# Filler matrix products on the TensorE around the router tail and the start of the expert block

A Trainium2 kernel in raw Bass, reviewed for correctness before it was run.

## The reference

~~~python
import math
import jax, jax.numpy as jnp
from jax import lax
import numpy as np
D_MODEL = 1024
BATCH = 1
SEQ = 512
DEPTH = 1
CHUNK = 64
N_META = 16
D_CONV = D_MODEL // 4
CONV_WIDTH = 31
N_Q_HEADS = 8
N_KV_HEADS = 2
HEAD_DIM = 64
D_ATTN = N_Q_HEADS * HEAD_DIM
D_KV = N_KV_HEADS * HEAD_DIM
WINDOW = 128
N_PREV_CHUNKS = WINDOW // CHUNK - 1
N_HGRN_HEADS = 4
HGRN_DIM = 64
D_HGRN = N_HGRN_HEADS * HGRN_DIM
D_MIX = D_CONV + D_ATTN + D_HGRN
IN_SPLITS = (2 * D_CONV, D_ATTN, D_KV, D_KV, D_HGRN, D_HGRN, D_HGRN, D_HGRN)
D_IN_PROJ = 2 * D_CONV + D_ATTN + 2 * D_KV + 4 * D_HGRN
N_GROUPS = 4
EXPERTS_PER_GROUP = 8
N_EXPERTS = N_GROUPS * EXPERTS_PER_GROUP
TOP_K = 2
D_EXPERT = D_MODEL // 4
EPS = 1e-6
kernel_name = "hymba_chunked_conv_swa_hgrn2_hmoe"
def _rmsnorm(x, g):
    xf = x.astype(jnp.float32)
    y = xf * lax.rsqrt(jnp.mean(xf * xf, axis=-1, keepdims=True) + EPS)
    return (y * g.astype(jnp.float32)).astype(x.dtype)
def _split_cols(u):
    pts = [int(p) for p in np.cumsum(np.array(IN_SPLITS))[:-1]]
    return jnp.split(u, pts, axis=-1)
def _alibi_slopes(n_heads):
    return jnp.exp2(-8.0 * (jnp.arange(n_heads, dtype=jnp.float32) + 1.0) / n_heads)
def _conformer_conv(u, dw_w, dw_b, ln_g, ln_b):
    a, gate = jnp.split(u, 2, axis=-1)
    h = a * jax.nn.sigmoid(gate)
    h = lax.conv_general_dilated(
        h, dw_w[:, None, :].astype(h.dtype), window_strides=(1,),
        padding=[(CONV_WIDTH - 1, 0)],
        dimension_numbers=('NWC', 'WIO', 'NWC'), feature_group_count=D_CONV)
    hf = (h + dw_b).astype(jnp.float32)
    mu = jnp.mean(hf, axis=-1, keepdims=True)
    var = jnp.mean(jnp.square(hf - mu), axis=-1, keepdims=True)
    hf = (hf - mu) * lax.rsqrt(var + EPS) * ln_g.astype(jnp.float32) + ln_b.astype(jnp.float32)
    return jax.nn.silu(hf).astype(u.dtype)
def _sink_attention(q, k, v, bias, valid, sinks):
    s = jnp.einsum('...ikgd,...jkd->...kgij', q, k).astype(jnp.float32) * (HEAD_DIM ** -0.5)
    s = jnp.where(valid, s + bias, -jnp.inf)
    sink = jnp.broadcast_to(sinks.astype(jnp.float32)[:, :, None, None], s.shape[:-1] + (1,))
    p = jax.nn.softmax(jnp.concatenate([s, sink], axis=-1), axis=-1)[..., :-1]
    return jnp.einsum('...kgij,...jkd->...ikgd', p.astype(v.dtype), v)
def _swa_mixer(q, k, v, sinks):
    B, L, _ = q.shape
    G = N_Q_HEADS // N_KV_HEADS
    q = q.reshape(B, L, N_KV_HEADS, G, HEAD_DIM)
    k = k.reshape(B, L, N_KV_HEADS, HEAD_DIM)
    v = v.reshape(B, L, N_KV_HEADS, HEAD_DIM)
    slopes = _alibi_slopes(N_Q_HEADS).reshape(N_KV_HEADS, G)
    sinks = sinks.reshape(N_KV_HEADS, G)
    qm, km, vm = q[:, :N_META], k[:, :N_META], v[:, :N_META]
    pm = jnp.arange(N_META)
    dist_m = jnp.abs(pm[:, None] - pm[None, :]).astype(jnp.float32)
    out_m = _sink_attention(qm, km, vm, -slopes[:, :, None, None] * dist_m, True, sinks)
    nc = (L - N_META) // CHUNK
    qr = q[:, N_META:].reshape(B, nc, CHUNK, N_KV_HEADS, G, HEAD_DIM)
    kr = k[:, N_META:].reshape(B, nc, CHUNK, N_KV_HEADS, HEAD_DIM)
    vr = v[:, N_META:].reshape(B, nc, CHUNK, N_KV_HEADS, HEAD_DIM)
    def shift(a, p):
        return jnp.pad(a, ((0, 0), (p, 0), (0, 0), (0, 0), (0, 0)))[:, :nc]
    prevs = list(range(N_PREV_CHUNKS, 0, -1))
    kb = jnp.concatenate([jnp.broadcast_to(km[:, None], (B, nc, N_META, N_KV_HEADS, HEAD_DIM))]
                         + [shift(kr, p) for p in prevs] + [kr], axis=2)
    vb = jnp.concatenate([jnp.broadcast_to(vm[:, None], (B, nc, N_META, N_KV_HEADS, HEAD_DIM))]
                         + [shift(vr, p) for p in prevs] + [vr], axis=2)
    c = jnp.arange(nc)[:, None]
    j = jnp.arange(CHUNK)[None, :]
    qpos = N_META + c * CHUNK + j
    kpos = jnp.concatenate([jnp.broadcast_to(pm[None], (nc, N_META))]
                           + [N_META + (c - p) * CHUNK + j for p in prevs] + [qpos], axis=1)
    kvalid = jnp.concatenate([jnp.ones((nc, N_META), bool)]
                             + [jnp.broadcast_to(c >= p, (nc, CHUNK)) for p in prevs]
                             + [jnp.ones((nc, CHUNK), bool)], axis=1)
    dist = jnp.abs(qpos[:, :, None] - kpos[:, None, :]).astype(jnp.float32)
    bias = -slopes[None, :, :, None, None] * dist[:, None, None]
    out_r = _sink_attention(qr, kb, vb, bias, kvalid[:, None, None, None, :], sinks)
    return jnp.concatenate([out_m.reshape(B, N_META, D_ATTN),
                            out_r.reshape(B, nc * CHUNK, D_ATTN)], axis=1)
def _hgrn2_chunk_step(S, inp):
    q, k, v, g = inp
    b = jnp.cumsum(g, axis=2)
    causal = jnp.tril(jnp.ones((CHUNK, CHUNK), bool))[:, :, None]
    decay = jnp.exp(jnp.where(causal, b[:, :, :, None, :] - b[:, :, None, :, :], -jnp.inf))
    A = jnp.einsum('bhtd,bhsd,bhtsd->bhts', q, k, decay)
    o = jnp.einsum('bhtd,bhde->bhte', q * jnp.exp(b), S) + jnp.einsum('bhts,bhse->bhte', A, v)
    b_last = b[:, :, -1:, :]
    S_new = jnp.exp(b_last[:, :, 0])[..., None] * S + jnp.einsum('bhsd,bhse->bhde', k * jnp.exp(b_last - b), v)
    return S_new, o
def _hgrn2_mixer(q, f_logit, i_in, g_out, lb, norm_g):
    B, L, _ = q.shape
    H, dk = N_HGRN_HEADS, HGRN_DIM
    f32 = jnp.float32
    qf = jax.nn.silu(q.astype(f32))
    z = f_logit.astype(f32)
    log_f = jnp.logaddexp(jnp.log(lb), jnp.log1p(-lb) + jax.nn.log_sigmoid(z))
    kf = (1.0 - lb) * jax.nn.sigmoid(-z)
    vf = i_in.astype(f32)
    pad = (-L) % CHUNK
    n = (L + pad) // CHUNK
    def to_chunks(a):
        a = jnp.pad(a, ((0, 0), (pad, 0), (0, 0)))
        return a.reshape(B, n, CHUNK, H, dk).transpose(1, 0, 3, 2, 4)
    S0 = jnp.zeros((B, H, dk, dk), f32)
    _, o = lax.scan(_hgrn2_chunk_step, S0, (to_chunks(qf), to_chunks(kf), to_chunks(vf), to_chunks(log_f)))
    o = o.transpose(1, 0, 3, 2, 4).reshape(B, n * CHUNK, H, dk)[:, pad:]
    o = o * lax.rsqrt(jnp.mean(o * o, axis=-1, keepdims=True) + EPS) * norm_g.astype(f32).reshape(H, dk)
    o = o.reshape(B, L, D_HGRN) * jax.nn.silu(g_out.astype(f32))
    return o.astype(q.dtype)
def _hier_moe(h, w_rg, b_rg, w_re, b_re, w_gate, w_up, w_down):
    B, L, D = h.shape
    f32 = jnp.float32
    x = h.reshape(-1, D)
    N = x.shape[0]
    p_group = jax.nn.softmax((x @ w_rg).astype(f32) + b_rg.astype(f32), axis=-1)
    g_w, g_idx = lax.top_k(p_group, 1)
    e_logits = ((x @ w_re).astype(f32) + b_re.astype(f32)).reshape(N, N_GROUPS, EXPERTS_PER_GROUP)
    e_logits = jnp.take_along_axis(
        e_logits, jnp.broadcast_to(g_idx[:, :, None], (N, 1, EXPERTS_PER_GROUP)), axis=1)[:, 0]
    p_exp = jax.nn.softmax(e_logits, axis=-1)
    e_w, e_idx = lax.top_k(p_exp, TOP_K)
    e_w = e_w / jnp.sum(e_w, axis=-1, keepdims=True)
    comb = jnp.sum(jax.nn.one_hot(e_idx, EXPERTS_PER_GROUP, dtype=f32) * e_w[..., None], axis=1) * g_w
    comb = jax.nn.one_hot(g_idx[:, 0], N_GROUPS, dtype=f32)[:, :, None] * comb[:, None, :]
    wg = w_gate.reshape(N_GROUPS, EXPERTS_PER_GROUP, D, D_EXPERT)
    wu = w_up.reshape(N_GROUPS, EXPERTS_PER_GROUP, D, D_EXPERT)
    wd = w_down.reshape(N_GROUPS, EXPERTS_PER_GROUP, D_EXPERT, D)
    y = jnp.zeros((N, D), f32)
    for grp in range(N_GROUPS):
        act = jax.nn.silu(jnp.einsum('nd,edf->nef', x, wg[grp])) * jnp.einsum('nd,edf->nef', x, wu[grp])
        act = act * comb[:, grp, :, None].astype(act.dtype)
        y = y + jnp.einsum('nef,efd->nd', act, wd[grp]).astype(f32)
    return y.reshape(B, L, D).astype(h.dtype)
def setup_inputs(seed: int = 0) -> dict:
    key = jax.random.key(seed)
    ks = jax.random.split(key, 24)
    def n(k, shape, scale):
        return scale * jax.random.normal(k, shape, jnp.float32)
    return {
        "x": n(ks[0], (BATCH, SEQ, D_MODEL), 1.0),
        "meta_tokens": n(ks[1], (N_META, D_MODEL), 1.0),
        "mix_norm": 1.0 + n(ks[2], (DEPTH, D_MODEL), 0.02),
        "w_in": n(ks[3], (DEPTH, D_MODEL, D_IN_PROJ), D_MODEL ** -0.5),
        "conv_dw_w": n(ks[4], (DEPTH, CONV_WIDTH, D_CONV), CONV_WIDTH ** -0.5),
        "conv_dw_b": n(ks[5], (DEPTH, D_CONV), 0.02),
        "conv_ln_g": 1.0 + n(ks[6], (DEPTH, D_CONV), 0.02),
        "conv_ln_b": n(ks[7], (DEPTH, D_CONV), 0.02),
        "attn_sinks": n(ks[8], (DEPTH, N_Q_HEADS), 0.5),
        "hgrn_lb_logits": n(ks[9], (DEPTH, D_HGRN), 0.5),
        "hgrn_norm_g": 1.0 + n(ks[10], (DEPTH, D_HGRN), 0.02),
        "w_out": n(ks[11], (DEPTH, D_MIX, D_MODEL), D_MIX ** -0.5),
        "ffn_norm": 1.0 + n(ks[12], (DEPTH, D_MODEL), 0.02),
        "w_router_group": n(ks[13], (DEPTH, D_MODEL, N_GROUPS), D_MODEL ** -0.5),
        "b_router_group": n(ks[14], (DEPTH, N_GROUPS), 0.01),
        "w_router_expert": n(ks[15], (DEPTH, D_MODEL, N_EXPERTS), D_MODEL ** -0.5),
        "b_router_expert": n(ks[16], (DEPTH, N_EXPERTS), 0.01),
        "w_exp_gate": n(ks[17], (DEPTH, N_EXPERTS, D_MODEL, D_EXPERT), D_MODEL ** -0.5),
        "w_exp_up": n(ks[18], (DEPTH, N_EXPERTS, D_MODEL, D_EXPERT), D_MODEL ** -0.5),
        "w_exp_down": n(ks[19], (DEPTH, N_EXPERTS, D_EXPERT, D_MODEL), D_EXPERT ** -0.5),
        "final_norm": 1.0 + n(ks[20], (D_MODEL,), 0.02),
    }
def reference(x, meta_tokens, mix_norm, w_in, conv_dw_w, conv_dw_b, conv_ln_g, conv_ln_b,
              attn_sinks, hgrn_lb_logits, hgrn_norm_g, w_out, ffn_norm, w_router_group,
              b_router_group, w_router_expert, b_router_expert, w_exp_gate, w_exp_up,
              w_exp_down, final_norm):
    B = x.shape[0]
    h_res = jnp.concatenate([jnp.broadcast_to(meta_tokens[None].astype(x.dtype), (B, N_META, D_MODEL)), x], axis=1)
    lbs = jnp.cumsum(jax.nn.softmax(hgrn_lb_logits.astype(jnp.float32), axis=0), axis=0)
    lbs = lbs - lbs[0]
    for l in range(DEPTH):
        h = _rmsnorm(h_res, mix_norm[l])
        u = h @ w_in[l]
        u_conv, q_a, k_a, v_a, q_h, f_h, i_h, g_h = _split_cols(u)
        y_conv = _conformer_conv(u_conv, conv_dw_w[l], conv_dw_b[l], conv_ln_g[l], conv_ln_b[l])
        y_attn = _swa_mixer(q_a, k_a, v_a, attn_sinks[l])
        y_hgrn = _hgrn2_mixer(q_h, f_h, i_h, g_h, lbs[l], hgrn_norm_g[l])
        h_res = h_res + jnp.concatenate([y_conv, y_attn, y_hgrn], axis=-1) @ w_out[l]
        h_res = h_res + _hier_moe(_rmsnorm(h_res, ffn_norm[l]), w_router_group[l], b_router_group[l],
                                  w_router_expert[l], b_router_expert[l], w_exp_gate[l],
                                  w_exp_up[l], w_exp_down[l])
    return _rmsnorm(h_res, final_norm)[:, N_META:]
_drawn_inputs = setup_inputs
def setup_inputs(seed=0):
    import zlib
    import numpy as np
    out = dict(_drawn_inputs(seed))
    spreads = {}
    factors = {'conv_ln_g': 9.369,
     'conv_ln_b': 3.949,
     'attn_sinks': 15.319,
     'hgrn_norm_g': 11.845,
     'b_router_group': 11.442,
     'b_router_expert': 12.745,
     'final_norm': 8.67,
     'ffn_norm': 2.673}
    for name, (base, spread) in spreads.items():
        noise = np.random.default_rng([zlib.crc32(name.encode()), seed]).standard_normal(out[name].shape)
        drawn = base * np.exp(spread * noise) if base else spread * noise
        out[name] = __import__('jax').numpy.asarray(drawn.astype(out[name].dtype))
    for name, factor in factors.items():
        out[name] = (out[name] * factor).astype(out[name].dtype)
    return out
~~~

## The kernel before

This version passed the check below.

Parts that the change does not touch are left out, as marked.

~~~python
import numpy as np
import concourse.bass as bass
from concourse import mybir
from contextlib import ExitStack
F32 = mybir.dt.float32
I32 = mybir.dt.int32
U32 = mybir.dt.uint32
ALU = mybir.AluOpType
ACT = mybir.ActivationFunctionType
AX = mybir.AxisListType.X
P = 128
D = 1024
KT = D // P
SEQ = 512
NT = SEQ // P
META = 16
CHUNK = 64
NC_ = SEQ // CHUNK
TAPS = 31
HD = 64
NQ, NKV = 8, 2
NE, NG, EPG = 32, 4, 8
DE = 256
EPS = 1e-6
LEVELS = (32, 16, 8, 4, 2, 1)
BC = 64
MORE = 2 * SEQ // BC
PAIRS = NE // 2
NCOL = PAIRS + MORE
XS = 4
SLOTS = 6
FAR = 8192
NEG = -1.0e30
C_A, C_GATE, C_Q, C_K, C_V = 0, 256, 512, 1024, 1152
C_HQ, C_HF, C_HI, C_HG = 1280, 1536, 1792, 2048
D_IN = 2304
K_ID = 0
K_ONE = K_ID + P
K_EPS = K_ONE + P
K_FIRST = K_EPS + 1
K_TRI = K_FIRST
K_MEAN = K_TRI + P
K_HEAD = K_MEAN + P
K_RESET = K_HEAD + P
K_MASK = K_RESET + SEQ
K_DIST = K_MASK + (len(LEVELS) + 1) * CHUNK
DW = CHUNK + META + P
K_IOTA = K_DIST + NT * DW
K_TOK = K_IOTA + P
K_THR = K_TOK + NT
NTHR = SEQ // BC - 1
K_ALL = K_THR + NTHR
# ... lines 53 to 79 left out
def trunk(nc, x, meta_tokens, mix_norm, w_in, conv_dw_w, conv_dw_b, conv_ln_g, conv_ln_b, attn_sinks,
# ... lines 81 to 83 left out
    with ctx:
        def sb(name, shape, dt=F32, of=ctx):
            return of.enter_context(nc.sbuf_tensor(name, shape, dt))
        def sem(name):
            return ctx.enter_context(nc.semaphore(name))
        bank = [ctx.enter_context(nc.psum_tensor(f"bank{i}", [P, 512], F32)) for i in range(8)]
        area_w = sb("area_w", [P, KT * D_IN])
        area_x = sb("area_x", [P, NT * D])
        cst = sb("cst", [P, K_ALL])
        cols = sb("cols", [P, 78])
        sink = sb("sink", [P, NQ])
# ... lines 95 to 115 left out
        TT = META + SEQ
# ... lines 117 to 143 left out
        A = hgrn_cols[2].rearrange("p (c t) -> p c t", c=2)
# ... lines 145 to 157 left out
        QUERY_BANK = (4, 5, 6, 5)
        o_sb, o_factor = kb[:, :, 0:SEQ], b[:, :, 0:SEQ]
        ident = cst[:, K_ID:K_ID + P]
        eps = cst[:, K_EPS:K_EPS + 1]
        one = cst[:, K_ONE:K_ONE + 1]
        ss, rstd = stat[:, 0:5], stat[:, 5:10]
        d_cst, d_rest, d_par, d_meta, d_sink = sem("d_cst"), sem("d_rest"), sem("d_par"), sem("d_meta"), sem("d_sink")
# ... lines 165 to 183 left out
        PIECE = KT * DE
# ... lines 185 to 188 left out
        JUNK = NT * 2 * D
# ... lines 190 to 192 left out
        yb = [area_m[:, 2 * KT * P + i * D:2 * KT * P + (i + 1) * D] for i in range(2)]
        sg, ab, aT = (cst[:, K_RESET + i * P:K_RESET + (i + 1) * P] for i in range(3))
        ye = [area_w[:, i * NT * D:(i + 1) * NT * D].rearrange("p (j d) -> p j d", j=NT) for i in range(2)]
        at[0] = 0
        NR = NG + NE
        logit = cut(area_m, NT * NR).rearrange("p (j n) -> p j n", j=NT)
        glog, gexp = (cut(area_m, NT * NG).rearrange("p (j n) -> p j n", j=NT) for _ in range(2))
        t4, oh4 = (cut(area_m, NT * NG).rearrange("p (j n) -> p j n", j=NT) for _ in range(2))
        ev, t32, both, rank = (cut(area_m, NT * NE).rearrange("p (j n) -> p j n", j=NT) for _ in range(4))
        picked, of_pick = (cut(area_m, 2 * NT * NE).rearrange("p (k j n) -> p k j n", k=2, j=NT) for _ in range(2))
        oh1, oh2 = picked[:, 0], picked[:, 1]
        count, extra, incl, first = (cut(area_m, NE) for _ in range(4))
        over = cut(area_m, NE * NTHR).rearrange("p (e m) -> p e m", e=NE)
        over4 = cut(area_m, 2 * NT * NTHR).rearrange("p (k j m) -> p k j m", k=2, j=NT)
        gm, gi, m1, m2, gsum, wd, tokf = (cut(area_m, NT) for _ in range(7))
        i12, qk, q1, rk, bk, ck, up_half = (cut(area_m, 2 * NT).rearrange("p (k j) -> p k j", k=2) for _ in range(7))
        i1, i2 = i12[:, 0], i12[:, 1]
        below = cut(area_m, MORE * NE).rearrange("p (m e) -> p m e", m=MORE)
        slot_is = cut(area_m, 2 * NT * P).rearrange("p (k j c) -> p k j c", k=2, j=NT)
        block_is = cut(area_m, 2 * NT * 2 * NCOL).rearrange("p (k j w b) -> p k j w b", k=2, j=NT, w=2)
        slot_to = cut(area_m, NCOL)
        assert at[0] <= KT * SEQ
        oproj = sem("oproj"); h2_done = sem("h2_done"); fstat = sem("fstat"); xf_ready = sem("xf_ready")
        d_norm = sem("d_norm"); xfT = sem("xfT"); hfT_a = sem("hfT_a"); hfT_v = sem("hfT_v"); d_rt = sem("d_rt"); d_gain = sem("d_gain")
        logits = sem("logits"); gdiff = sem("gdiff"); gprob = sem("gprob"); ediff = sem("ediff"); eprob = sem("eprob")
        picks = sem("picks"); ranks = sem("ranks"); match = sem("match"); slots = sem("slots"); routed = sem("routed")
        d_gu = [sem(f"d_gu{i}") for i in range(SLOTS)]; d_dn = [sem(f"d_dn{i}") for i in range(SLOTS)]
        d_xg = [sem(f"d_xg{i}") for i in range(XS)]; d_sc = [sem(f"d_sc{i}") for i in range(2)]
        xT_made = sem("xT_made"); xT_a = sem("xT_a"); xT_v = sem("xT_v")
        gu_done = sem("gu_done"); sg_ready = sem("sg_ready"); act_ready = sem("act_ready")
        aT_made = sem("aT_made"); aT_ready = sem("aT_ready"); dn_done = sem("dn_done"); y_lo = sem("y_lo"); y_hi = sem("y_hi")
        nstep = sem("nstep"); first_sum = sem("first_sum")
        m_free = sem("m_free"); m_w = sem("m_w"); m_col = sem("m_col"); m_xg = sem("m_xg")
        m_xT = sem("m_xT"); m_xTa = sem("m_xTa"); m_xTv = sem("m_xTv"); m_gu = sem("m_gu"); m_sg = sem("m_sg"); m_act = sem("m_act")
        m_aT = sem("m_aT"); m_aTr = sem("m_aTr"); m_down = sem("m_down"); m_ylo = sem("m_ylo"); m_yhi = sem("m_yhi"); m_sc = sem("m_sc")
        d_ye = [sem(f"d_ye{j}") for j in range(NT)]; summed = sem("summed"); ostat = sem("ostat"); o_ready = sem("o_ready"); d_out = sem("d_out")
        passed = sem("passed")
        PROD = (["gate0", "gate1", "a0", "a1", "hq0", "hq1", "hg0", "hg1", "hf0", "hf1", "k",
                 "v0", "v1", "v2", "v3", "vm"])
        WITH_META = ["gate0", "gate1", "a0", "a1", "hf0", "hf1", "k"]
        COL = {"gate0": C_GATE, "gate1": C_GATE + P, "a0": C_A, "a1": C_A + P, "hq0": C_HQ, "hq1": C_HQ + P,
               "hg0": C_HG, "hg1": C_HG + P, "hf0": C_HF, "hf1": C_HF + P, "k": C_K}
        LOADS = [(C_GATE, 256), (C_A, 256), (C_HQ, 256), (C_HG, 256), (C_HF, 256), (C_K, 256), (C_HI, 256), (C_Q, 512)]
        LOAD_OF = {"gate": 0, "a": 1, "hq": 2, "hg": 3, "hf": 4, "k": 5, "v": 6}
        EVAC = [n for n in PROD if n not in ("a0", "a1")]
        def made(n):
            return PROD.index(n) + 1
        def taken(n):
            return EVAC.index(n) + 1
        def pbank(n):
            return bank[PROD.index(n) % 4]
        def mcols(n):
            return bank[4 + WITH_META.index(n) % 2][:, 0:META]
        def expert_at(s_):
            return s_ // 2 + PAIRS * (s_ % 2)
        def load_gate_up(sp, of, slot, d):
            for n, w in enumerate((w_exp_gate, w_exp_up)):
                sp.dma_start(w_gate_up[slot][:, n], of(w).rearrange("(p k) n -> p k n", k=KT)).then_inc(d, 16)
        def load_down(sp, of, slot, d):
            sp.dma_start(w_down[slot], of(w_exp_down).rearrange("(f p) n -> p f n", f=2)).then_inc(d, 16)
        mixer_ctx = ExitStack()
        block = mixer_ctx.enter_context(nc.Block())
        @block.sync
        def _(sp):
            sp.dma_start(meta_x[:, :], meta_tokens).then_inc(d_meta, 16)
            for j in range(NT):
                sp.dma_start(xs[:, j, :], x[0, j * P:(j + 1) * P, :]).then_inc(d_x[j], 16)
            sp.dma_start(cst[:, K_FIRST:], table[:, K_FIRST:]).then_inc(d_rest, 16)
            w_v = w_in[0].rearrange("(k p) n -> p k n", p=P)
            for i, (c0, n) in enumerate(LOADS):
                sp.dma_start(w_in_sb[:, :, c0:c0 + n], w_v[:, :, c0:c0 + n]).then_inc(d_win[i], 16)
            sp.wait_ge(q_made, 4)
            wo_v = w_out[0].rearrange("(k p) n -> p k n", p=P)
            for i in range(2):
                sp.dma_start(w_out_sb[:, :, i * 512:(i + 1) * 512], wo_v[:, :, i * 512:(i + 1) * 512]).then_inc(d_wout[i], 16)
            sp.wait_ge(g_done, 14)
            sp.dma_start(xs, x[0].rearrange("(j p) d -> p j d", p=P)).then_inc(d_resid, 16)
            def of(s_):
                return lambda w: w[0, expert_at(s_)]
            sp.wait_ge(y_h, 2)
            load_gate_up(sp, of(0), 0, d_gu[0])
            sp.wait_ge(y_a, 2 * NT)
            for s_ in (1, 2):
                load_gate_up(sp, of(s_), s_, d_gu[s_])
                load_down(sp, of(s_), s_, d_dn[s_])
            sp.wait_ge(oproj, 2 * NT)
            load_down(sp, of(0), 0, d_dn[0])
            load_gate_up(sp, of(3), 3, d_gu[3])
            load_down(sp, of(3), 3, d_dn[3])
            sp.wait_ge(xf_ready, NT)
            sp.wait_ge(logits, NT)
            for s_ in (4, 5):
                load_gate_up(sp, of(s_), s_, d_gu[s_])
                load_down(sp, of(s_), s_, d_dn[s_])
        @block.scalar
        def _(act):
            an = [0]
            def step(ins):
                an[0] += 1
                ins.then_inc(a_step, 1)
                act.wait_ge(a_step, an[0])
            act.dma_start(cst[:, 0:K_FIRST], table[:, 0:K_FIRST]).then_inc(d_cst, 16)
            act.dma_start(rows[0:62, :], conv_dw_w[0].rearrange("t (c p) -> (t c) p", p=P)).then_inc(d_par, 16)
            act.dma_start(rows[62:70, :], mix_norm[0].rearrange("(c p) -> c p", p=P)).then_inc(d_par, 16)
            for i, a in enumerate((conv_dw_b, conv_ln_g, conv_ln_b, hgrn_norm_g)):
                act.dma_start(rows[70 + 2 * i:72 + 2 * i, :], a[0].rearrange("(c p) -> c p", p=P)).then_inc(d_par, 16)
            act.dma_start(sink[:, :], attn_sinks.to_broadcast([P, NQ])).then_inc(d_sink, 16)
            act.wait_ge(d_cst, 16)
            act.preload_act_table_set("natural_log_exp_and_others")
            for j in [4, 0, 1, 2, 3]:
                rws = META if j == 4 else P
                src = meta_x[:, :] if j == 4 else xs[:, j, :]
                act.wait_ge(d_meta if j == 4 else d_x[j], 16)
                junk = area_g[0:rws, 2 * (TAPS - 1 + TT):2 * (TAPS - 1 + TT) + D]
                step(nc.scalar.activation(junk, src, ACT.Square, accum_out=ss[0:rws, j:j + 1]))
                step(nc.scalar.activation(rstd[0:rws, j:j + 1], ss[0:rws, j:j + 1], ACT.Ln, bias=eps[0:rws], scale=1.0 / D))
                nc.scalar.activation(rstd[0:rws, j:j + 1], rstd[0:rws, j:j + 1], ACT.Exp, scale=-0.5).then_inc(rstd_ready, 1)
            act.wait_ge(rstd_ready, 5)
# ... lines 311 to 436 left out
            U = 2 * NT
# ... lines 438 to 460 left out
        def _(dve):
# ... lines 462 to 470 left out
            V = nc.vector
# ... lines 472 to 517 left out
            for i in range(2):
                mark(V.tensor_tensor_scan(b[:, i, 0:META], cst[:, K_ONE:K_ONE + META], lf[:, i, 0:META], 0.0, ALU.mult, ALU.add))
                ins = V.tensor_tensor_scan(b[:, i, META:], cst[:, K_RESET:K_RESET + SEQ], lf[:, i, META:], 0.0, ALU.mult, ALU.add)
                if i == 0:
                    mark(ins)
# ... lines 523 to 586 left out
            for n in range(2 * (nl + 1)):
                ti, l = n % 2, (nl - n // 2)
                dve.wait_ge(g_done, n + 1)
                m = cst[:, K_MASK + l * CHUNK:K_MASK + (l + 1) * CHUNK].unsqueeze(1).to_broadcast([P, NC_, CHUNK])
                g = bank[2 + n % 2][:, :].rearrange("p (c t) -> p c t", t=CHUNK)
                a = A[:, ti, :].rearrange("p (c t) -> p c t", t=CHUNK)
# ... lines 593 to 601 left out
            def biased(u):
# ... lines 603 to 606 left out
                lo = HD if p == 0 else 0
                dist = cst[:, K_DIST + p * DW + lo:K_DIST + (p + 1) * DW]
                for h in range(4):
                    s = bank[2 * (u % 2) + h % 2][:, (h // 2) * DW + lo:(h // 2 + 1) * DW]
# ... lines 611 to 658 left out
            U = 2 * NT
# ... lines 660 to 683 left out
            def first_max(v, n, m, i, t, oh):
                iota = cst[:, K_IOTA:K_IOTA + n].unsqueeze(1).to_broadcast([P, NT, n])
                step(V.tensor_reduce(m, v, AX, ALU.max))
                step(V.tensor_tensor(t, v, m.unsqueeze(2).to_broadcast([P, NT, n]), ALU.is_equal))
# ... lines 688 to 717 left out
            step(V.tensor_copy(count, bank[1][:, NT * NE:NT * NE + NE]))
            thr = cst[:, K_THR:K_THR + NTHR]
            step(V.tensor_tensor(over, count.unsqueeze(2).to_broadcast([P, NE, NTHR]),
                                 thr.unsqueeze(1).to_broadcast([P, NE, NTHR]), ALU.is_gt))
            step(V.tensor_reduce(extra, over, AX, ALU.add))
            ones = cst[:, K_ONE:K_ONE + NE]
            step(V.tensor_tensor_scan(incl, ones, extra, 0.0, ALU.mult, ALU.add))
            mark(V.tensor_tensor(first, incl, extra, ALU.subtract))
            step(V.tensor_tensor(below, incl.unsqueeze(1).to_broadcast([P, MORE, NE]),
                                 cst[:, K_IOTA:K_IOTA + MORE].unsqueeze(2).to_broadcast([P, MORE, NE]), ALU.is_le))
            step(V.tensor_reduce(over[:, 0:MORE, 0], below, AX, ALU.add))
            mark(V.tensor_scalar(tab[0:1, 1:1 + MORE], over[0:1, 0:MORE, 0], float(NE - 1), None, ALU.min))
# ... lines 730 to 748 left out
            mark(V.scalar_tensor_tensor(out=ck, in0=up_half, scalar=float(BC), in1=ck, op0=ALU.mult, op1=ALU.add))
            step(V.tensor_scalar(tokf, cst[:, K_TOK:K_TOK + NT], -float(FAR), None, ALU.add))
            for k in range(2):
                for j in range(NT):
                    mark(V.tensor_scalar(slot_is[:, k, j, :], cst[:, K_IOTA:K_IOTA + P], ck[:, k, j:j + 1], None, ALU.is_equal))
                    mark(V.tensor_scalar(block_is[:, k, j, 0, :], cst[:, K_IOTA:K_IOTA + NCOL], bk[:, k, j:j + 1],
                                         tokf[:, j:j + 1], ALU.is_equal, ALU.mult))
                    if k:
                        mark(V.tensor_scalar(block_is[:, k, j, 1, :], cst[:, K_IOTA:K_IOTA + NCOL], bk[:, k, j:j + 1],
                                             float(SEQ), ALU.is_equal, ALU.mult))
            dve.wait_ge(v_step, vn[0])
# ... lines 760 to 766 left out
        def _(pe):
            T = nc.tensor
            pe.wait_ge(d_cst, 16)
            pe.wait_ge(d_par, 96)
            T.transpose(bank[6][:, 0:78], rows[:, :], ident[0:78, 0:78]).then_inc(par_T, 1)
            pe.wait_ge(xn_ready, 1)
            for k in range(KT):
                ins = T.transpose(bank[7][:, k * META:(k + 1) * META], meta_x[:, k * P:(k + 1) * P], ident[0:META, 0:META])
            ins.then_inc(metaT, 1)
            for j in range(NT):
# ... lines 777 to 780 left out
                for k in range(KT):
                    ins = T.transpose(bank[k][:, j * P:(j + 1) * P], xs[:, j, k * P:(k + 1) * P], ident)
                ins.then_inc(xT_done, 1)
            pe.wait_ge(hT_v, 5)
# ... lines 785 to 818 left out
            for ti in range(2):
                for r in range(4):
                    T.transpose(bank[5 + ti][:, r * P:(r + 1) * P], kb[:, ti, META + r * P:META + (r + 1) * P], ident)
                ins = T.transpose(bank[7][0:META, ti * P:(ti + 1) * P], kb[:, ti, 0:META], ident)
                ins.then_inc(kbT, 1)
            rest = [(i, k) for i in range(4) for k in range(KT)]
# ... lines 825 to 840 left out
            for c in range(NC_):
                o = bank[c // 4][:, (c % 4) * P:(c % 4) * P + P].rearrange("p (i e) -> p i e", i=2)
                for ti in range(2):
                    for hp in range(2):
                        s = slice(hp * HD, hp * HD + HD)
                        if c == 0:
                            sm = slice(hp * HD, hp * HD + META)
                            ins = T.matmul(o[s, ti, :], k2m[sm, ti, :], v2m[sm, ti, :], start=True, stop=True)
                        else:
                            ins = T.matmul(o[s, ti, :], k2[s, c - 1, ti, :], v2[s, c - 1, ti, :], start=True, stop=True)
            ins.then_inc(u_done, 1)
            pe.wait_ge(conv_done, 2)
            pe.wait_ge(d_rest, 16)
            mean = cst[:, K_MEAN:K_MEAN + P]
            for i in range(2):
                ins = T.matmul(bank[7][:, :], mean, mixT[:, i, :], start=(i == 0), stop=(i == 1))
            ins.then_inc(mean_done, 1)
            def scores(u):
# ... lines 859 to 861 left out
                for h in range(4):
# ... lines 863 to 866 left out
                    if p:
                        T.matmul(o[:, 0:HD], q, kT[s, g, t0 - CHUNK:t0], start=True, stop=True)
                    T.matmul(o[:, HD:HD + META], q, kT[s, g, 0:META], start=True, stop=True)
                    ins = T.matmul(o[:, HD + META:], q, kT[s, g, t0:t0 + P], start=True, stop=True)
                ins.then_inc(s_done, 1)
            nl = len(LEVELS)
            pe.wait_ge(kf_ready, 1)
            for n in range(2 * (nl + 1)):
# ... lines 875 to 879 left out
                for c in range(NC_):
                    for hp in range(2):
# ... lines 882 to 885 left out
                        else:
                            kk = qq = lev[l][s, ti, t]
                        ins = T.matmul(bank[2 + n % 2][s, t], kk, qq, start=True, stop=True)
                ins.then_inc(g_done, 1)
                some_queries(2)
# ... lines 891 to 901 left out
            def hgrn_output(ti):
# ... lines 903 to 906 left out
                for c in range(NC_):
                    for hp in range(2):
                        s = slice(hp * HD, hp * HD + HD)
                        t = slice(c * CHUNK, (c + 1) * CHUNK)
                        T.matmul(bank[7][s, t], v2[s, c, ti, :], A[s, ti, t], start=True, stop=False)
                        ins = T.matmul(bank[7][s, t], state[s, c, ti, :], qb[s, ti, t], start=False, stop=True)
                ins.then_inc(o_done, 1)
            def hgrn_means(ti):
                pe.wait_ge(osq_done, ti + 1)
                T.matmul(bank[7][:, :], cst[:, K_HEAD:K_HEAD + P], qf[:, ti, :], start=True, stop=True).then_inc(ms_done, 1)
            def turn(u):
                pe.wait_ge(p_ready, u + 1)
# ... lines 919 to 923 left out
                for h in range(4):
                    T.transpose(bank[5][0:HD + META - lo, h * P:(h + 1) * P], sc[i][:, h, lo:HD + META], ident)
                    ins = T.transpose(bank[6][:, h * P:(h + 1) * P], sc[i][:, h, HD + META:], ident)
                ins.then_inc(pT, 1)
            def values(u):
# ... lines 929 to 933 left out
                for h in range(4):
                    o = bank[4][(h % 2) * HD:(h % 2) * HD + HD, (h // 2) * P:(h // 2 + 1) * P]
                    e = slice(g * HD, g * HD + HD)
                    if p == 0:
                        T.matmul(o, vm[0:META, e], pa[0:META, h * P:(h + 1) * P], start=True, stop=False)
                    else:
                        T.matmul(o, vp[0:HD + META, p, e], pa[0:HD + META, h * P:(h + 1) * P], start=True, stop=False)
                    ins = T.matmul(o, va[:, p, e], pb[:, h * P:(h + 1) * P], start=False, stop=True)
                ins.then_inc(pv, 1)
            def project(i):
                j, n = i // 2, i % 2
                if i == 0:
                    pe.wait_ge(y_c, 2)
                    pe.wait_ge(y_h, 2)
                if n == 0:
                    pe.wait_ge(y_a, 2 * j + 2)
                if j == 0:
                    pe.wait_ge(d_wout[n], 16)
                if i >= 1:
                    pe.wait_ge(h2_done, i)
                for k in range(KT):
                    ins = T.matmul(bank[7][:, :], mixT[:, k, j * P:(j + 1) * P], w_out_sb[:, k, n * 512:(n + 1) * 512],
                                   start=(k == 0), stop=(k == KT - 1))
                ins.then_inc(oproj, 1)
            def router_turn(j):
                pe.wait_ge(xf_ready, j + 1)
                for k in range(KT):
                    ins = T.transpose(bank[2 * j + k // 4][:, (k % 4) * P:(k % 4 + 1) * P], xf[:, j, k * P:(k + 1) * P], ident)
                ins.then_inc(xfT, 1)
            def router(j):
                if j == 0:
                    pe.wait_ge(d_rt, 64)
                pe.wait_ge(hfT_a, j + 1)
                pe.wait_ge(hfT_v, j + 1)
                for k in range(KT):
                    ins = T.matmul(bank[0][:, j * NR:(j + 1) * NR], mixT[:, k, j * P:(j + 1) * P], wr[:, k, :],
                                   start=(k == 0), stop=(k == KT - 1))
                ins.then_inc(logits, 1)
            pe.wait_ge(crstd, 1)
            U = 2 * NT
            for u in range(U):
                if u + 2 < U:
                    scores(u + 2)
                turn(u)
                if u < 2:
                    hgrn_output(u)
                else:
                    project(u - 2)
                values(u)
                if u < 2:
                    hgrn_means(u)
            router_turn(0)
            router_turn(1)
            project(6)
            router(0)
            router(1)
            project(7)
            router_turn(2)
            router_turn(3)
            router(2)
            router(3)
            pe.wait_ge(picks, 1)
            tri, ones = cst[:, K_TRI:K_TRI + P], cst[:, K_ONE:K_ONE + P]
            for j in range(NT + 1):
                o = bank[1][:, j * NE:(j + 1) * NE]
                for i in range(j):
                    ins = T.matmul(o, ones, both[:, i, :], start=(i == 0), stop=(i == j - 1 and j == NT))
                if j < NT:
                    T.matmul(o, tri, both[:, j, :], start=(j == 0), stop=True)
            ins.then_inc(ranks, 1)
            pe.wait_ge(match, 1)
            for k in range(2):
                for j in range(NT):
                    T.matmul(bank[2][:, 0:NCOL], slot_is[:, k, j, :], block_is[:, k, j, 0, :],
                             start=(k == j == 0), stop=(k == 1 and j == NT - 1))
            for j in range(NT):
                ins = T.matmul(bank[2][:, NCOL:2 * NCOL], slot_is[:, 1, j, :], block_is[:, 1, j, 1, :],
                               start=(j == 0), stop=(j == NT - 1))
            ins.then_inc(slots, 1)
        @block.gpsimd
        def _(pool):
            Q = nc.gpsimd
            pool.wait_ge(product, 1)
            Q.dma_start(wr[:, :, 0:NG], w_router_group[0].rearrange("(k p) n -> p k n", p=P)).then_inc(d_rt, 16)
            Q.dma_start(wr[:, :, NG:], w_router_expert[0].rearrange("(k p) n -> p k n", p=P)).then_inc(d_rt, 16)
            Q.dma_start(rbias[:, 0:NG], b_router_group[0:1, :].to_broadcast([P, NG])).then_inc(d_rt, 16)
            Q.dma_start(rbias[:, NG:], b_router_expert[0:1, :].to_broadcast([P, NE])).then_inc(d_rt, 16)
            Q.dma_start(gain, ffn_norm[0:1, :].to_broadcast([P, D])).then_inc(d_gain, 16)
            Q.dma_start(gain_out, final_norm.rearrange("(a d) -> a d", a=1).to_broadcast([P, D])).then_inc(d_gain, 32)
            for j in range(NT):
                pool.wait_ge(xf_ready, j + 1)
                Q.dma_start(normed[j * P:(j + 1) * P, :], xf[:, j, :]).then_inc(d_norm, 16)
            pool.wait_ge(d_norm, 16 * NT)
            pool.wait_ge(routed, 1)
        mixer_ctx.close()
        NB = NE
        def turn_x(T, src):
            cols_of = src.rearrange("p (d k) -> p k d", k=KT)
            for k in range(KT):
                ins = T.transpose(bank[2 + k // 4][:, (k % 4) * P:(k % 4 + 1) * P], cols_of[:, k, :], ident)
            return ins
        def gate_up(T, out_b, x, slot, ks):
            for k in ks:
                for h in range(2):
                    ins = T.matmul(out_b[h * BC:(h + 1) * BC, 0:2 * P], x[:, k, :],
                                   w_gate_up[slot][:, :, k, h * P:(h + 1) * P], start=(k == 0), stop=(k == KT - 1))
            return ins
        def turn_act(T):
            return T.transpose(bank[4][:, 0:P], ab, ident)
        def down(T, out_b, slot):
            for f in range(2):
                for n in range(2):
                    ins = T.matmul(out_b[n * BC:(n + 1) * BC, :], aT[:, f * BC:(f + 1) * BC],
                                   w_down[slot][:, f, n * 512:(n + 1) * 512], start=(f == 0), stop=(f == 1))
            return ins
        def xT_half(i, h):
            return xT[i % 2][:, 4 * h:4 * h + 4, :]
        def bank_half(h):
            return bank[2 + h][:, :].rearrange("p (k c) -> p k c", k=4)
        def y_part(buf, par, n):
            return buf[par * BC:(par + 1) * BC, n * 512:(n + 1) * 512]
        experts = ctx.enter_context(nc.Block())
        @experts.sync
        def _(sp):
            for b_ in range(SLOTS, NB):
                slot, use = b_ % SLOTS, b_ // SLOTS
                sp.wait_ge(gu_done, b_ - SLOTS + 1)
                load_gate_up(sp, lambda w: w[0, expert_at(b_)], slot, d_gu[slot])
                sp.wait_ge(dn_done, b_ - SLOTS + 1)
                load_down(sp, lambda w: w[0, expert_at(b_)], slot, d_dn[slot])
            more = sp.value_load(tab[0:1, 0:1], min_val=0, max_val=MORE)
            with sp.If(more > 0):
                with sp.Fori(0, more) as m:
                    e = sp.value_load(tab[0:1, bass.ds(m + 1, 1)], min_val=0, max_val=NE - 1)
                    of = lambda w: w[0, bass.ds(e, 1)].rearrange("a k n -> (a k) n")
                    sp.wait_ge(m_free, m + 1)
                    sp.sem_inc(passed, 1)
# ... lines 1071 to 1084 left out
        def _(act):
            A_ = nc.scalar
# ... lines 1087 to 1126 left out
        def _(dve):
            V = nc.vector
# ... lines 1129 to 1149 left out
                if b_ % 2 and b_ + 1 < NB:
                    x_half(b_ // 2 + 1)
                gated(b_)
                if b_ >= 1:
                    y_out(b_ - 1)
            act_turned(NB - 1)
            y_out(NB - 1)
            more = dve.value_load(tab[0:1, 0:1], min_val=0, max_val=MORE)
            with dve.If(more > 0):
                with dve.Fori(0, more) as m:
                    dve.wait_ge(m_xT, m + 1)
                    V.tensor_copy(xT_half(0, 1), bank_half(1)).then_inc(m_xTv, 1)
                    dve.wait_ge(m_sg, m + 1)
                    V.tensor_tensor(ab, sg, bank[0][:, P:2 * P], ALU.mult).then_inc(m_act, 1)
                    dve.wait_ge(m_aT, m + 1)
                    V.tensor_copy(aT, bank[4][:, 0:P]).then_inc(m_aTr, 1)
                    dve.wait_ge(m_down, m + 1)
                    V.tensor_copy(y_part(yb[0], 0, 1), bank[5][BC:P, :]).then_inc(m_yhi, 1)
            def row_sum(j):
                dve.wait_ge(d_ye[j], 32)
                V.scalar_tensor_tensor(out=xs[:, j, :], in0=ye[0][:, j, :], scalar=w1[:, j:j + 1], in1=xs[:, j, :],
                                       op0=ALU.mult, op1=ALU.add).then_inc(first_sum, 1)
                dve.wait_ge(first_sum, j + 1)
                V.scalar_tensor_tensor(out=xs[:, j, :], in0=ye[1][:, j, :], scalar=w2[:, j:j + 1], in1=xs[:, j, :],
                                       op0=ALU.mult, op1=ALU.add).then_inc(summed, 1)
            def row_norm(j):
                dve.wait_ge(ostat, j + 1)
                V.scalar_tensor_tensor(out=xs[:, j, :], in0=xs[:, j, :], scalar=rstd[:, j:j + 1], in1=gain_out,
                                       op0=ALU.mult, op1=ALU.mult).then_inc(o_ready, 1)
            row_sum(0)
            for j in range(1, NT):
                row_sum(j)
                row_norm(j - 1)
            row_norm(NT - 1)
        @experts.tensor
        def _(pe):
            T = nc.tensor
            def x_turn(i):
                pe.wait_ge(d_xg[i % XS], 16 * (i // XS + 1))
                if i >= 1:
                    pe.wait_ge(xT_a, i)
                    pe.wait_ge(xT_v, i)
                turn_x(T, xg[i % XS]).then_inc(xT_made, 1)
            def x_of(b_):
                return xT[(b_ // 2) % 2][:, :, (b_ % 2) * BC:(b_ % 2 + 1) * BC]
            def act_turn(b_):
                pe.wait_ge(act_ready, b_ + 1)
                if b_ >= 1:
                    pe.wait_ge(aT_ready, b_)
                turn_act(T).then_inc(aT_made, 1)
            def out_of(b_):
                pe.wait_ge(aT_ready, b_ + 1)
                pe.wait_ge(d_dn[b_ % SLOTS], 16 * (b_ // SLOTS + 1))
                if b_ >= 2:
                    pe.wait_ge(y_lo, b_ - 1)
                    pe.wait_ge(y_hi, b_ - 1)
                down(T, bank[5 + b_ % 2], b_ % SLOTS).then_inc(dn_done, 1)
            x_turn(0)
            for b_ in range(NB):
                if b_ % 2 == 0:
                    pe.wait_ge(xT_a, b_ // 2 + 1)
                    pe.wait_ge(xT_v, b_ // 2 + 1)
                if b_ >= 2:
                    pe.wait_ge(act_ready, b_ - 1)
                pe.wait_ge(d_gu[b_ % SLOTS], 32 * (b_ // SLOTS + 1))
                gate_up(T, bank[b_ % 2], x_of(b_), b_ % SLOTS, range(KT // 2))
                if b_ >= 1:
                    act_turn(b_ - 1)
                if b_ % 2 and b_ + 1 < NB:
                    x_turn(b_ // 2 + 1)
                gate_up(T, bank[b_ % 2], x_of(b_), b_ % SLOTS, range(KT // 2, KT)).then_inc(gu_done, 1)
                if b_ >= 1:
                    out_of(b_ - 1)
            act_turn(NB - 1)
            out_of(NB - 1)
            more = pe.value_load(tab[0:1, 0:1], min_val=0, max_val=MORE)
            with pe.If(more > 0):
                with pe.Fori(0, more) as m:
                    pe.wait_ge(m_xg, m * 16 + 16)
                    pe.sem_inc(passed, 1)
                    turn_x(T, xg[0]).then_inc(m_xT, 1)
                    pe.wait_ge(m_xTa, m + 1)
                    pe.wait_ge(m_xTv, m + 1)
                    pe.wait_ge(m_w, m * 48 + 48)
                    gate_up(T, bank[0], xT[0][:, :, 0:BC], 0, range(KT)).then_inc(m_gu, 1)
                    pe.wait_ge(m_act, m + 1)
                    pe.sem_inc(passed, 1)
                    turn_act(T).then_inc(m_aT, 1)
                    pe.wait_ge(m_aTr, m + 1)
                    down(T, bank[5], 0).then_inc(m_down, 1)
        @experts.gpsimd
        def _(pool):
            Q = nc.gpsimd
            def rows_in(i):
                if i >= XS:
                    pool.wait_ge(xT_made, i - XS + 1)
                Q.indirect_dma_start(xg[i % XS], None, normed,
                                     bass.IndirectOffsetOnAxis(ap=idx_g[:, i:i + 1].bitcast(U32), axis=0),
                                     bounds_check=SEQ - 1, oob_is_err=False).then_inc(d_xg[i % XS], 16)
            def rows_out(i):
                pool.wait_ge(y_lo, 2 * i + 2)
                pool.wait_ge(y_hi, 2 * i + 2)
                Q.indirect_dma_start(expert_out, bass.IndirectOffsetOnAxis(ap=idx_s[:, i:i + 1].bitcast(U32), axis=0),
                                     yb[i % 2], None, bounds_check=2 * SEQ - 1, oob_is_err=False).then_inc(d_sc[i % 2], 16)
            def column(dst, idx, m, steps):
                Q.tensor_copy(dst, idx[0:BC, bass.ds(m + PAIRS, 1)]).then_inc(m_col, 1)
                pool.wait_ge(m_col, steps)
                pool.sem_inc(passed, 1)
            for i in range(XS - 1):
                rows_in(i)
            for i in range(PAIRS):
                if i + XS - 1 < PAIRS:
                    rows_in(i + XS - 1)
                rows_out(i)
            for s_ in range(XS):
                pool.wait_ge(d_xg[s_], 16 * (PAIRS // XS))
# ... lines 1266 to 1285 left out
_INS = ["x", "meta_tokens", "mix_norm", "w_in", "conv_dw_w", "conv_dw_b", "conv_ln_g", "conv_ln_b", "attn_sinks",
        "hgrn_norm_g", "w_out", "ffn_norm", "w_router_group", "b_router_group", "w_router_expert",
        "b_router_expert", "w_exp_gate", "w_exp_up", "w_exp_down", "final_norm"]
def kernel(**inputs):
# ... lines 1290 to 1295 left out
    for name in _INS:
        a = _np.ascontiguousarray(inputs[name])
        arrays[f"in_{name}"] = a
        args.append(nc.dram_tensor(f"in_{name}", a.shape, _mybir.dt.from_np(a.dtype), kind="ExternalInput").ap())
    arrays["in_table"] = shape_constants()
    args.append(nc.dram_tensor("in_table", arrays["in_table"].shape, F32, kind="ExternalInput").ap())
    normed = nc.dram_tensor("normed", (SEQ, D), F32, kind="Internal").ap()
    expert_out = nc.dram_tensor("expert_out", (2 * SEQ, D), F32, kind="Internal").ap()
    out = nc.dram_tensor("out_0", (1, SEQ, D), F32, kind="ExternalOutput").ap()
# ... lines 1305 to 1308 left out
~~~

## The change

While VectorE and ScalarE work through routing, the TensorE idles long enough for its clock gate to fall back to half rate, so the expert products start cold. The change adds a helper, `idle_products`, that issues full-width products of the identity with constant columns already resident in `cst`, and drops their result in `bank[4]`. Small counts are placed in the gaps of the router tail, after the rank and slot products, and around the first expert transpose. No semaphore and no later value is meant to depend on them.

~~~diff
--- before.py
+++ after.py
@@ -249,8 +249,11 @@
             for n, w in enumerate((w_exp_gate, w_exp_up)):
                 sp.dma_start(w_gate_up[slot][:, n], of(w).rearrange("(p k) n -> p k n", k=KT)).then_inc(d, 16)
         def load_down(sp, of, slot, d):
             sp.dma_start(w_down[slot], of(w_exp_down).rearrange("(f p) n -> p f n", f=2)).then_inc(d, 16)
+        def idle_products(T, n):
+            for _ in range(n):
+                T.matmul(bank[4][:, :], ident, cst[:, 0:512], start=True, stop=True)
         mixer_ctx = ExitStack()
         block = mixer_ctx.enter_context(nc.Block())
         @block.sync
         def _(sp):
@@ -988,11 +991,13 @@
             router(0)
             router(1)
             project(7)
             router_turn(2)
+            idle_products(T, 2)
             router_turn(3)
             router(2)
             router(3)
+            idle_products(T, 7)
             pe.wait_ge(picks, 1)
             tri, ones = cst[:, K_TRI:K_TRI + P], cst[:, K_ONE:K_ONE + P]
             for j in range(NT + 1):
                 o = bank[1][:, j * NE:(j + 1) * NE]
@@ -1000,8 +1005,9 @@
                     ins = T.matmul(o, ones, both[:, i, :], start=(i == 0), stop=(i == j - 1 and j == NT))
                 if j < NT:
                     T.matmul(o, tri, both[:, j, :], start=(j == 0), stop=True)
             ins.then_inc(ranks, 1)
+            idle_products(T, 12)
             pe.wait_ge(match, 1)
             for k in range(2):
                 for j in range(NT):
                     T.matmul(bank[2][:, 0:NCOL], slot_is[:, k, j, :], block_is[:, k, j, 0, :],
@@ -1009,8 +1015,9 @@
             for j in range(NT):
                 ins = T.matmul(bank[2][:, NCOL:2 * NCOL], slot_is[:, 1, j, :], block_is[:, 1, j, 1, :],
                                start=(j == 0), stop=(j == NT - 1))
             ins.then_inc(slots, 1)
+            idle_products(T, 3)
         @block.gpsimd
         def _(pool):
             Q = nc.gpsimd
             pool.wait_ge(product, 1)
@@ -1203,9 +1210,11 @@
                 if b_ >= 2:
                     pe.wait_ge(y_lo, b_ - 1)
                     pe.wait_ge(y_hi, b_ - 1)
                 down(T, bank[5 + b_ % 2], b_ % SLOTS).then_inc(dn_done, 1)
+            idle_products(T, 4)
             x_turn(0)
+            idle_products(T, 1)
             for b_ in range(NB):
                 if b_ % 2 == 0:
                     pe.wait_ge(xT_a, b_ // 2 + 1)
                     pe.wait_ge(xT_v, b_ // 2 + 1)
~~~

## The check

The check is the build for the chip, then a run in the instruction-level simulator with its race detector on. The run must end, and the outputs must be finite and agree with the reference within bounds. The ways it can end:

A. it passes
B. a data race: two accesses to the same memory (SBUF, PSUM or DRAM) that nothing orders, a PSUM bank conflict among them
C. a semaphore race: a wait that different increments can meet, or an increment or clear that is not ordered with a wait and can change what the wait sees
D. deadlock or hang: instructions wait on each other for ever, whether the build finds the cycle, the simulator stops, or the run times out
E. NaN or inf turns up in an output or on the way
F. wrong values: finite, but they differ from the reference by more than the check allows
G. a read of memory that was never written or still holds another tile's data, or an access out of bounds
H. the build refuses the kernel: no space, an operand or instruction that the hardware rules do not allow, or a check of the builder such as low-precision accumulation
I. the chip stops the program with an error

## The review, before the run

The helper's legality comes first. `T.matmul(bank[4][:, :], ident, cst[:, 0:512], start=True, stop=True)` has K=128, M=128, N=512 in fp32. The output is one 2 KiB bank per partition, which is the limit for one matmul.

Operand reads are safe. Columns 0:512 cover K_ID (0), K_ONE (128), K_EPS (256), K_TRI (257) and K_MEAN (385 to 512). The PE has already passed `pe.wait_ge(d_cst, 16)` and `pe.wait_ge(d_rest, 16)`, so these columns are loaded. The expert block reuses `cst` for `sg, ab, aT` only from K_RESET = 641, so nothing overwrites them.

Semaphores are safe. The helper increments nothing and waits on nothing, so every count is unchanged and no new cycle of waits appears.

The remaining risk is the destination, `bank[4]`, at each of the six places.

1. **Between `router_turn(2)` and `router_turn(3)`, 2 products.** `router_turn(j)` writes `bank[2 * j + k // 4][:, (k % 4) * P:(k % 4 + 1) * P]`.
   - For j=0 that is banks 0 and 1, for j=1 banks 2 and 3, for j=2 **banks 4 and 5**, and for j=3 banks 6 and 7.
   - After `router_turn(2)`, `bank[4]` therefore holds the transposed k=0..3 slices of `xf[:, 2]`. The last transpose signals with `ins.then_inc(xfT, 1)`.
   - The evacuation into `mixT` belongs to ScalarE and VectorE, which report through `hfT_a` and `hfT_v`. Their code is not shown, but they must read bank 4 after `xfT` reaches 3.
   - The PE waits for those reports only in `router(2)`, at `pe.wait_ge(hfT_a, j + 1)` and `pe.wait_ge(hfT_v, j + 1)`. That comes after the two filler products and after `router_turn(3)`.
   - `router_turn(3)` waits only on `xf_ready`, and the filler comes before it anyway. Nothing orders the evacuating read of bank 4 against the two full-bank writes.
   - The writes cover all 512 columns and 128 partitions, so they overlap the read byte for byte. The Trainium skill's PSUM page says a TensorE write and another engine's access to the same bank and quadrant at once is a collision.
   - If the filler lands first, half of the third token tile's features become identity and ones/mean constants. That would corrupt its routing logits.

2. **After `router(3)`, 7 products.** `router(2)` has waited for `hfT_a` and `hfT_v` to reach 3, so bank 4 is drained. Safe.

3. **After `ranks`, 12 products.** Rank counts are in bank 1 and logits in bank 0. Bank 4 has no live data. Safe.

4. **After `slots`, 3 products.** The slot result is in bank 2. Safe.

5. **Before `x_turn(0)`, 4 products, and after it, 1.** `x_turn` uses banks 2 and 3. The first use of bank 4 in this block is `turn_act`, on the same in-order PE, and its reader waits on `aT_made`. Safe.

Earlier users of bank 4 are also finished. The `values(u)` results there have been consumed before `router_turn(2)`, because `project(6)` waits `y_a` at 2*3+2 = 8. The fault is therefore not a leftover from attention; it is the live j=2 transpose.

Accumulation state is not at risk elsewhere. Every filler has `start=True` and touches bank 4 only, where no group is left open. Deadlock and build refusal have no support in the change. The constants are finite, so NaN is unlikely.

The place deserving least trust is `idle_products(T, 2)` right after `router_turn(2)`. The detector should report the unordered write and read before values are compared. Wrong values would come first only if the hidden evacuation happens to wait for a later `xfT` count.

A 4%, B 89%, C 1%, D 1%, E 0.5%, F 3%, G 0.5%, H 0.5%, I 0.5%.

Forecast: B.

## The result

The version failed with a data race.

~~~text
PsumBankConflict: PSUM bank conflict (core 0): DVE READ(bank4) and the earlier PE WRITE(bank4) both use PSUM bank 4, partitions 0-31, and nothing orders them: the earlier instruction is PE instruction #955 and engine DVE is only synchronized with PE instructions through #953. Two engines may not access one 2048-byte PSUM bank within the same 32-partition quadrant at the same time, reads included and whether or not their bytes overlap (here partitions 0-127 on PE and 0-127 on DVE): the bank is one single-ported RAM per partition and the hardware does not arbitrate. On trn2 the NEFF runs to completion and NRT reports TRAINIUM_NC_ERROR_TYPE_PSUM_COLLISION (NRT_EXEC_COMPLETED_WITH_ERR, code 1004), a colliding read can return corrupted data and a colliding Activation or DVE write is mostly dropped; measured for every pairing of a PE write, an Activation read or write and a DVE read or write in one block, clean across quadrants and across banks. Order the two with a semaphore wait, or put them on different banks. (neuron-cc's scheduler fences such pairs, in a pass concourse does not run; Tile serializes the accesses to each PSUM bank.)
Prior Instruction I-2171 :  PE Matmult out=[dt.float32@bank4_set:[[512, 128], [1, 512]]] in=[dt.float32@cst_set:[[2572, 128], [1, 512]], dt.float32@cst_set:[[2572, 128], [1, 128]]] start_tensor_calc=True stop_tensor_calc=True tile_size=(128, 128) tile_position=(0, 0) 
Current Instruction I-915 : DVE TensorCopy wait:S[xfT]>=3 out=[dt.float32@area_m_set+256:[[4096, 128], [512, 4], [1, 128]]] in=[dt.float32@bank4_set:[[512, 128], [1, 512]]]  update:S[hfT_v]++1
~~~

## The repair

A later version passed the same check. Against the failing version:

~~~diff
--- before.py
+++ after.py
@@ -244,21 +244,21 @@
         def mcols(n):
             return bank[4 + WITH_META.index(n) % 2][:, 0:META]
         def expert_at(s_):
             return s_ // 2 + PAIRS * (s_ % 2)
         def load_gate_up(sp, of, slot, d):
             for n, w in enumerate((w_exp_gate, w_exp_up)):
                 sp.dma_start(w_gate_up[slot][:, n], of(w).rearrange("(p k) n -> p k n", k=KT)).then_inc(d, 16)
         def load_down(sp, of, slot, d):
             sp.dma_start(w_down[slot], of(w_exp_down).rearrange("(f p) n -> p f n", f=2)).then_inc(d, 16)
-        def idle_products(T, n):
+        def idle_products(T, n, to=3):
             for _ in range(n):
-                T.matmul(bank[4][:, :], ident, cst[:, 0:512], start=True, stop=True)
+                T.matmul(bank[to][:, :], ident, cst[:, 0:512], start=True, stop=True)
         mixer_ctx = ExitStack()
         block = mixer_ctx.enter_context(nc.Block())
         @block.sync
         def _(sp):
             sp.dma_start(meta_x[:, :], meta_tokens).then_inc(d_meta, 16)
             for j in range(NT):
                 sp.dma_start(xs[:, j, :], x[0, j * P:(j + 1) * P, :]).then_inc(d_x[j], 16)
             sp.dma_start(cst[:, K_FIRST:], table[:, K_FIRST:]).then_inc(d_rest, 16)
             w_v = w_in[0].rearrange("(k p) n -> p k n", p=P)
@@ -1205,21 +1205,21 @@
                     pe.wait_ge(aT_ready, b_)
                 turn_act(T).then_inc(aT_made, 1)
             def out_of(b_):
                 pe.wait_ge(aT_ready, b_ + 1)
                 pe.wait_ge(d_dn[b_ % SLOTS], 16 * (b_ // SLOTS + 1))
                 if b_ >= 2:
                     pe.wait_ge(y_lo, b_ - 1)
                     pe.wait_ge(y_hi, b_ - 1)
                 down(T, bank[5 + b_ % 2], b_ % SLOTS).then_inc(dn_done, 1)
-            idle_products(T, 4)
+            idle_products(T, 4, 7)
             x_turn(0)
-            idle_products(T, 1)
+            idle_products(T, 1, 7)
             for b_ in range(NB):
                 if b_ % 2 == 0:
                     pe.wait_ge(xT_a, b_ // 2 + 1)
                     pe.wait_ge(xT_v, b_ // 2 + 1)
                 if b_ >= 2:
                     pe.wait_ge(act_ready, b_ - 1)
                 pe.wait_ge(d_gu[b_ % SLOTS], 32 * (b_ // SLOTS + 1))
                 gate_up(T, bank[b_ % 2], x_of(b_), b_ % SLOTS, range(KT // 2))
                 if b_ >= 1:
~~~

## Which parts matter

Each of these was run through the same check:

- only the part of the repair at lines 253 to 255 (from `def idle_products(T, n):`) of the failing version: failed with a data race, as before

## Why

**The fault.** The helper writes a whole PSUM bank:

`T.matmul(bank[4][:, :], ident, cst[:, 0:512], start=True, stop=True)`

One of its calls, `idle_products(T, 2)`, sits directly after `router_turn(2)`. That turn writes `bank[2 * j + k // 4]`. For j = 2 this is bank 4 for k = 0..3 and bank 5 for k = 4..7. When the fillers are issued, bank 4 holds the transposed first half of the third token tile.

**What was ordered.** `router_turn(2)` makes the third increment of `xfT`, on its last transpose. The DVE copy in the message waits for that, `wait:S[xfT]>=3`. It reads all of bank 4 into `area_m_set+256` and then increments `hfT_v`. The offset 256 is 2 * P, the columns of tile j = 2.

The PE learns that the copy is finished from `pe.wait_ge(hfT_v, j + 1)` in `router(2)`. In PE order that comes after the two fillers and after `router_turn(3)`. So the DVE copy and the fillers both follow the last transpose, and neither waits for the other.

**The message.** DVE is synchronized "only … through #953", and the unordered PE instruction is #955. No PE instruction stands between the increment of `xfT` and the two fillers. If #953 is the incrementing transpose, #954 and #955 are the two fillers. The printed operands agree: a 512-column output in bank 4, with 512 and 128 columns of `cst` as inputs.

This is more than a shared bank. The filler replaces the data the copy is meant to fetch. Since `ident` is the identity, the bank would then hold `cst[:, 0:512]`.

**The repair.** The new default `to=3` moves the four mixer calls to bank 3. At the place of the fault bank 3 is free:
- It was last written by `router_turn(1)`.
- `router(1)` waited for `hfT_a` and `hfT_v` to reach 2, and it comes before `router_turn(2)` in PE order.
- `router_turn(3)` uses banks 6 and 7.
- The later rank and slot products use banks 1 and 2.

This removes the overwrite itself, so it is a cure and does not merely quiet the detector.

**The two expert-block calls.** They are not part of the original fault. Their readers and writers of bank 4 look ordered in the failing version. The call after `x_turn(0)` must change because the helper's default did. `x_turn(0)` writes banks 2 and 3, so `idle_products(T, 1)` on bank 3 could overwrite live transposes before `xT_half(0, 1)` is copied from `bank_half(1)`.

The run with only the helper lines changed failed with a data race again, which fits this. Its message is not printed, so the exact pair is inferred. The argument `7` sends both calls to a bank that no shown expert line uses. `router(3)` has already waited for the copies out of `router_turn(3)`.

The four fillers before `x_turn(0)` probably did not need to leave bank 3, and the other three mixer calls probably did not need to leave bank 4. Neither is run. Sending only the call after `router_turn(2)` to bank 3 is a smaller repair that the code supports, also not run.

**Not settled.** The evidence does not show which engine empties bank 5 or bank 3 after a router turn, or whether the failing version's values would have been wrong, since the run stopped at the conflict.

## On a chip

Yes, it can do harm: the Trainium skill's PSUM page says the hardware does not arbitrate a TensorE write against a VectorE read of one bank and quadrant at the same time, that such a run ends with error 1004, and that colliding reads mostly return wrong data. The code adds a second harm that needs no collision: fillers that land before the copy leave constants where half of the third tile's router input should be.

## The review in hindsight

The forecast was right in letter and in place. The deciding step was to expand `bank[2 * j + k // 4]` for each j and find that j = 2 owns banks 4 and 5 at the moment `idle_products(T, 2)` is issued. The review then asked where the PE learns that the bank is drained, and found it only in `router(2)`: "That comes after the two filler products and after `router_turn(3)`." The message bears out the waits it inferred for the unseen copy, `xfT` at 3 and an increment of `hfT_v`.

It also checked the other call sites one by one and called them safe. No run contradicts that for the failing version. It saw both the bank conflict and the overwritten data, and put the detector first, which is what happened. No real flaw shows.

## What to carry to other kernels

A product whose result nobody wants still writes a real PSUM bank, so each call site of such a helper needs its own check: which bank holds data not yet copied out, and has the PE already waited for that copy? Expand computed bank indices such as `bank[2 * j + k // 4]` for the exact value of j around the insertion. When a shared scratch bank is moved, check every caller again: changing the default bank alone still failed with a data race here. Following a write in PE order says nothing about whether another engine has read it.
